# A change to a kernel

A Trainium2 kernel in Tile for eight cores. Each change is traced through the code before it is run; then its result is given, and at the end why.

## The inputs

From the reference program:

~~~python
D_MODEL = 1024
BATCH = 1
SEQ = 256
DEPTH = 1
DEC_BATCH = 1
DEC_SEQ = 256
PAST_LEN = 128
GRID_W = 64
NA_HEADS = 8
NA_HEAD_DIM = 64
NA_WIDTH = NA_HEADS * NA_HEAD_DIM
NA_ROWS = 8
NA_COLS = 16
NA_KEY_COLS = 2 * NA_COLS
SG_WIDTH = 512
SG_GROUPS = 4
SG_GROUP_DIM = SG_WIDTH // SG_GROUPS
SG_CHUNK = 128
CV_WIDTH = 512
CV_KERNEL = 31
IN_WIDTH = 3 * NA_WIDTH + 2 * SG_WIDTH + 2 * CV_WIDTH
SPLIT_POINTS = (NA_WIDTH, 2 * NA_WIDTH, 3 * NA_WIDTH, 3 * NA_WIDTH + SG_WIDTH,
                3 * NA_WIDTH + 2 * SG_WIDTH, 3 * NA_WIDTH + 2 * SG_WIDTH + CV_WIDTH)
N_BRANCH = 3
N_EXPERTS = 16
N_GROUPS = 4
EXPERTS_PER_GROUP = N_EXPERTS // N_GROUPS
TOP_K = 2
EXPERT_FF = 512
ALPHA = (2 * DEPTH) ** 0.25
BETA = (8 * DEPTH) ** -0.25
LN_EPS = 1e-5
NEG_INF = -1e30
kernel_name = "hybrid_na_sgmlp_conv_moe_encoder"
~~~

The reference program's inputs, by name, type and shape, before any split over the cores:

~~~text
x_prompt: bfloat16 [1, 256, 1024]
x_sample: bfloat16 [1, 256, 1024]
emb_ln_g: bfloat16 [1024]
emb_ln_b: bfloat16 [1024]
w_in: bfloat16 [1, 1024, 3584]
b_in: bfloat16 [1, 3584]
w_gate: bfloat16 [1, 1024, 3072]
b_gate: bfloat16 [1, 3072]
rpb: bfloat16 [1, 8, 15, 31]
w_a_o: bfloat16 [1, 512, 1024]
sg_ln_g: bfloat16 [1, 512]
sg_ln_b: bfloat16 [1, 512]
w_s: bfloat16 [1, 4, 128, 128]
b_s: bfloat16 [1, 4, 128]
w_b_o: bfloat16 [1, 512, 1024]
conv_w: bfloat16 [1, 31, 512]
conv_b: bfloat16 [1, 512]
cv_ln_g: bfloat16 [1, 512]
cv_ln_b: bfloat16 [1, 512]
w_c_o: bfloat16 [1, 512, 1024]
w_o: bfloat16 [1, 1024, 1024]
b_o: bfloat16 [1, 1024]
ln1_g: bfloat16 [1, 1024]
ln1_b: bfloat16 [1, 1024]
w_router: bfloat16 [1024, 16]
b_router: bfloat16 [16]
w_e1: bfloat16 [1, 16, 1024, 512]
w_e3: bfloat16 [1, 16, 1024, 512]
w_e2: bfloat16 [1, 16, 512, 1024]
ln2_g: bfloat16 [1, 1024]
ln2_b: bfloat16 [1, 1024]
~~~

## The kernel

This version passes the check below. Parts that the changes do not touch are left out, as marked.

~~~python
import numpy as np
import ml_dtypes
import concourse.bass as bass
import concourse.tile as tile
from concourse import mybir
from concourse.libnrt import (
    PhysicalAddress,
    get_dma_mask_from_physical,
    logical_to_physical_core_id,
)
from concourse.kernels.custom_comms.operand import DstId, remote_transfer
BF = mybir.dt.bfloat16
F32 = mybir.dt.float32
F16 = mybir.dt.float16
U32 = mybir.dt.uint32
ACT = mybir.ActivationFunctionType
ALU = mybir.AluOpType
AX = mybir.AxisListType
ENG = mybir.EngineType
ALPHA = 2.0 ** 0.25
EPS = 1e-5
NEG = -1e30
# ... lines 23 to 42 left out
def routes(arm, targets, per):
    src = arm.pa.phys
    base = arm.logical - arm.logical % 8
    phys = [
        logical_to_physical_core_id(base + t, arm.node_id_4, trn_type="TRN2")
        for t in targets
    ]
    reach = [get_dma_mask_from_physical(src, p) for p in phys]
    order = sorted(range(len(targets)), key=lambda j: bin(reach[j]).count("1"))
    taken, masks = 0, {}
    for j in order:
        free = reach[j] & ~taken
        mine = [e for e in range(16) if free >> e & 1][:per]
        assert len(mine) == per, (src, phys[j], hex(free))
        masks[j] = mine
        for e in mine:
            taken |= 1 << e
    return [(PhysicalAddress.from_phys(phys[j]), masks[j]) for j in range(len(targets))]
def mask_of(engines):
    return sum(1 << e for e in engines)
def kernel(tc, ins, outs):
    nc = tc.nc
    pe, dve, act, pool, sp = nc.tensor, nc.vector, nc.scalar, nc.gpsimd, nc.sync
    def w(name):
        return ins[name]
# ... lines 68 to 93 left out
    ):
        _n = [0]
        def t(shape, dt=BF, name=None, tag=""):
            _n[0] += 1
            return sb.tile(shape, dt, name=f"{name or 't'}_{_n[0]}", tag=tag)
        def ps(shape, dt=F32, pl=None):
            _n[0] += 1
            return (pl or psA).tile(shape, dt, name=f"ps_{_n[0]}", tag="ps")
        SR = t([128, 8, 8], F32, "SR")
        Fcs = t([128, 4, 512], F16, "Fcs")
        Fa = t([128, 4, 256], F16, "Fa")
        mgr = [t([128, 4, 64], F16, f"mgr{m}") for m in range(2)]
        xat = t([128, 2, 8, 256], F16, "xat")
        xa = [xat[:, n] for n in range(2)]
        fin = t([128, 8, 512], BF, "fin")
        gt = t([64, 8, 3], F32, "gt")
        yrt = t([128, 4096], BF, "yr")
        yr = [
            yrt[:, 8 * a : 8 * a + 8 * n].rearrange("p (r f) -> p r f", r=8)
            for a, n in ((0, 256), (256, 128), (384, 128))
        ]
        big = t([128, 8192], BF, "big")
        cn = t([128, 8, 2], F32, "cn")
        with tc.collective(
            replica_groups=[list(range(8))],
            shared_outs=[SR[:], Fcs[:], Fa[:], mgr[0][:], mgr[1][:], xat[:], gt[:], yrt[:], fin[:], big[:], cn[:]],
            sems=17,
        ) as cc:
            s_t, s_c, s_a, s_m, s_m1, s_x, s_g, s_y0, s_y1, s_f0, s_f1, s_x2, s_y2, s_n, s_z, s_h0, s_h1 = cc.sems
            with tc.manual_schedule():
                CB = t([128, 768], BF, "CB")
                CFb = t([128, 194], BF, "CFb")
                CF = t([128, 194], F32, "CF")
# ... lines 127 to 139 left out
                W = {n: t([128, 8, 128], BF, "W" + n, "W" + n) for n in ("q", "k", "v", "u", "s", "a", "g")}
                Wgt = [t([128, 8, 256], BF, f"Wgt{b}", f"Wgt{b}") for b in range(3)]
                RE = t([16, 128], BF, "RE")
                RA = t([39, 128], BF, "RA")
                RB = t([11, 128], BF, "RB")
                RC = t([16, 128], BF, "RC")
                ROWS = t([14, 512], BF, "ROWS")
# ... lines 147 to 150 left out
                WO = big[:].rearrange("p (k f) -> p k f", k=8)
# ... lines 152 to 156 left out
                def row(name, width=128):
                    a = w(name)
                    a = a[0] if len(a.shape) == 2 else a[:]
                    return a.rearrange("(k p) -> k p", p=width)
                def load_wo(k, n):
                    sp.dma_start(
                        out=WO[:, k : k + n, :],
                        in_=w("w_o")[0, 128 * k : 128 * (k + n), :].rearrange("(k p) f -> p k f", p=128),
                    )
                names = ("emb_ln_g", "emb_ln_b", "b_o", "ln1_g", "ln1_b", "ln2_g", "ln2_b")
                col = {"q": 0, "k": 512, "v": 1024, "u": 1536, "s": 2048, "a": 2560, "g": 3072}
                def load_row(n):
                    j = names.index(n)
                    sp.dma_start(out=ROWS[2 * j : 2 * j + 2, :], in_=row(n, 512))
                def load_x(m):
                    sp.dma_start(out=Wx[m][:], in_=w(f"w_{m}_o")[0].rearrange("(s p) f -> p s f", p=128))
                for arm in tc.SwitchCoreId([ENG.SP], n=128):
                    me = arm.logical % 8
                    i = me % 4
                    xb = w("x_prompt") if me < 4 else w("x_sample")
                    def load_w(n):
                        c0 = col[n] + 128 * i
                        sp.dma_start(
                            out=W[n][:],
                            in_=w("w_in")[0, :, c0 : c0 + 128].rearrange("(k p) f -> p k f", p=128),
                        )
                    def load_t7(h):
                        base = w("rpb")[0, h, 4:11, :]
                        sp.dma_start(
                            out=T7[64 * h : 64 * h + 64, :, :],
                            in_=bass.AP(
                                tensor=base.tensor, offset=base.offset - 48, ap=[[1, 64], [31, 7], [1, 64]]
                            ),
                        )
                    def load_bgate(br):
                        c0 = br * 1024 + 256 * i
                        sp.dma_start(
                            out=RB[2 * br : 2 * br + 2, :],
                            in_=w("b_gate")[0, c0 : c0 + 256].rearrange("(m p) -> m p", p=128),
                        )
                    def load_rb(r_, n):
                        sp.dma_start(out=RB[r_ : r_ + 1, :], in_=w(n)[0] if n == "b_s" else w(n)[:, :])
                    def load_wgt(br):
                        c0 = br * 1024 + 256 * i
                        sp.dma_start(
                            out=Wgt[br][:],
                            in_=w("w_gate")[0, :, c0 : c0 + 256].rearrange("(k p) f -> p k f", p=128),
                        )
                    def load_xo(h):
                        sp.dma_start(
                            out=xo[h * 64 : h * 64 + 64, :],
                            in_=xb[0, 64 * i : 64 * i + 64, h * 512 : h * 512 + 512],
                        )
                    sp.dma_start(out=xin[0][:, 0:512], in_=xb[0, 0:128, 0:512])
                    sp.dma_start(out=xin[0][:, 512:1024], in_=xb[0, 0:128, 512:1024])
                    sp.dma_start(out=xin[1][:], in_=xb[0, 128:256, :])
                    sp.dma_start(out=CB[:], in_=const_bf[:, :])
                    sp.dma_start(out=RE[0:8, :], in_=row("emb_ln_g"))
                    sp.dma_start(out=RE[8:16, :], in_=row("emb_ln_b"))
                    sp.dma_start(out=RA[0:31, :], in_=w("conv_w")[0])
                    load_w("a")
                    sp.dma_start(
                        out=RA[31:38, :],
                        in_=w("b_in")[0, :].rearrange("(s j p) -> j s p", s=7, p=128)[i],
                    )
                    sp.dma_start(out=RA[38:39, :], in_=w("conv_b")[:, :])
                    load_w("g")
                    load_w("s")
                    sp.dma_start(out=wsr[:], in_=w("w_s")[0, 0])
                    load_w("u")
                    load_bgate(0)
                    load_w("q")
                    load_t7(0)
                    load_bgate(1)
                    load_t7(1)
                    load_w("k")
                    load_bgate(2)
                    load_wgt(2)
                    load_rb(6, "cv_ln_g")
                    load_w("v")
                    load_x("c")
                    load_rb(7, "cv_ln_b")
                    load_rb(8, "sg_ln_g")
                    load_xo(0)
                    load_xo(1)
                    sp.dma_start(out=CFb[:], in_=const_f[:, :])
                    load_rb(9, "sg_ln_b")
                    load_rb(10, "b_s")
                    load_row("emb_ln_g")
                    load_row("emb_ln_b")
                def load_e(tiles, name, e, ks=slice(None)):
                    sp.dma_start(
                        out=tiles[e][:, ks], in_=w(name)[0, e].rearrange("(k p) f -> p k f", p=128)[:, ks]
                    )
                def hold(dst, src, eng=pool):
                    eng.tensor_copy(dst, src)
                mhalf = t([128, 4], F32, "mhalf")
                hp = t([128, 286], F16, "hp")
                wz = t([128, 128], BF, "wz")
                dve.memset(wz[:], 0.0)
                pool.memset(mhalf[:], -0.5)
                none8 = t([64, 8], F32, "none8")
                pool.memset(none8[:], -1.0)
                pool.memset(hp[:], 0.0)
                mkb = t([64, 9, 2], BF, "mkb")
                pool.memset(mkb[:], 0.0)
                pool.memset(onf[:], 1.0)
                eps1 = t([128, 1], F32, "eps1")
                pool.memset(eps1[:], EPS)
                epsc = t([128, 2], F32, "epsc")
                pool.memset(epsc[:, 0:1], 0.0)
                pool.memset(epsc[:, 1:2], EPS * 512.0)
                def rstd_of(var_ap, n):
                    ve = t([128, n], F32, "ve")
                    dve.tensor_scalar(ve[:], var_ap, EPS, None, op0=ALU.add)
                    r = t([128, n], F32, "rstd")
                    pool.tensor_tensor(r[:], ve[:], mhalf[:, 0:n], op=ALU.pow)
                    return r
                def pick(lo, n, rows):
                    return ident[0:rows, lo : lo + 1].broadcast_to([rows, n])
                def warm(n, wide=False):
                    pw = ps([128, 512])
                    for _ in range(n):
                        if wide:
                            pe.matmul(pw[:], lhsT=wz[:], rhs=CB[:, 0:512], start=True, stop=True)
                        else:
                            pe.matmul(pw[:, 0:128], lhsT=wz[:], rhs=wz[:], start=True, stop=True)
                def proj(n):
                    o = ps([128, 256])
                    for j, k in enumerate((0, 1, 5, 2, 6, 3, 7, 4)):
                        pe.matmul(o[:], lhsT=W[n][:, k, :], rhs=xT[:, k, :], start=(j == 0), stop=(j == 7))
                    return o
                def send_quad(*sends):
                    for arm in tc.SwitchCoreId([ENG.Pool], n=128):
                        me = arm.logical % 8
                        q0 = me // 4 * 4
                        to = routes(arm, [q0 + j for j in range(4)], 4)
                        for src, dst, sem in sends:
                            cc.remote_dma_fused(
                                [
                                    remote_transfer(
                                        dst_ids=[DstId(rid=pa.rid, pnc=pa.pnc)],
                                        dma_engine_mask=mask_of(en),
                                        remote_sem=sem.sem,
                                        src=src(j),
                                        dst=dst[:, me % 4, :],
                                    )
                                    for j, (pa, en) in enumerate(to)
                                ]
                            )
                def arrived(dst, sem, inc=16):
                    cc.wait_inc(sem, inc, acquire=[dst])
                def pair_sum(pq, part, j, n):
                    pe.matmul(pq[:], lhsT=pairavg, rhs=part, start=(j == 0), stop=(j == n - 1))
                def rstd_pair(pq):
                    m = t([128, 1], F32)
                    dve.tensor_copy(m[:], pq[:, 0:1])
                    ve = t([128, 1], F32)
                    dve.scalar_tensor_tensor(
                        ve[:], m[:], m[:], pq[:, 1:2], op0=ALU.mult, op1=ALU.subtract, reverse1=True
                    )
                    r = t([128, 1], F32)
                    pool.tensor_tensor(r[:], ve[:], mhalf[:, 0:1], op=ALU.pow)
                    return m, r
                def sum_sq(src, dst):
                    junk = t([128, 512], BF, "junk", "xg_")
                    act.activation(junk[:, 0 : src.shape[-1]], src, ACT.Square, accum_out=dst)
                hv = {}
                def spread(n, scale=1.0, pool_=None):
                    j = names.index(n)
                    ph = ps([128, 512], F32, pool_ or psB)
                    for h in range(2):
                        pe.matmul(
                            ph[64 * h : 64 * h + 64, :], lhsT=pick(2 * j + h, 64, 14), rhs=ROWS[:],
                            start=True, stop=True,
                        )
                    hv[n] = t([128, 512], F32, n, f"hv{j % 5}")
                    act.activation(hv[n][:], ph[:], ACT.Copy, scale=scale)
                warm(48)
                ident16 = t([128, 128], F16, "ident16")
# ... lines 337 to 346 left out
                def x_stats(T, h):
                    dve.bn_stats(st0[T][:, h, :], xin[T][:, h * 512 : h * 512 + 512])
                def x_rstd(T):
                    dve.bn_aggr(mv0[T][:], st0[T][:])
                    return rstd_of(mv0[T][:, 1:2], 1)
                def x_norm(T, r):
                    dve.tensor_scalar(
                        xh[T][:], xin[T][:], mv0[T][:, 0:1], r[:], op0=ALU.subtract, op1=ALU.mult
                    )
# ... lines 356 to 358 left out
                def x_transpose(T):
                    ts = slice(T * 128, T * 128 + 128)
                    for k in (4, 5, 6, 7, 0, 1, 2, 3) if T == 0 else (0, 1, 2, 3, 5, 6, 7, 4):
                        if k < 4:
                            dst = tpA[:, k, ts]
                        elif T == 0:
                            dst = tpB[0][:, k - 4, :]
                        else:
                            dst = tpD[:] if k == 4 else tpB[1][:, k - 5, :]
                        pe.transpose(dst, xh[T][:, k * 128 : k * 128 + 128], ident16[:])
                def x_drain_act(T):
                    for k in range(4 + T, 8):
                        act.activation(
                            xT[:, k, T * 128 : T * 128 + 128], tpB[T][:, k - 4 - T, :], ACT.Identity,
                            bias=embb[:, k : k + 1], scale=embg[:, k : k + 1],
                        )
                def x_drain_dve():
                    for k in range(5):
                        dve.tensor_scalar(
                            xT[:, k, :] if k < 4 else xT[:, k, 128:256], tpA[:, k, :] if k < 4 else tpD[:],
                            embg[:, k : k + 1], embb[:, k : k + 1], op0=ALU.mult, op1=ALU.add,
                        )
# ... lines 381 to 390 left out
                PA = t([128, 39], F32, "PA")
# ... lines 392 to 397 left out
                x_drain_dve()
                pool.tensor_copy(idf[:], ident)
                cw = PA[:, 0:31]
                bcf = PA[:, 31:38]
                bq8 = t([128, 1], F32, "bq8")
                bg2 = t([128, 1], F32, "bg2")
                pool.tensor_scalar(bg2[:], bcf[:, 6:7], 0.5, None, op0=ALU.mult)
                pool.tensor_scalar(bq8[:], bcf[:, 0:1], 0.125, None, op0=ALU.mult)
                NP = 21
                dg = yrt[:, 0 : NP * 128].rearrange("p (k c) -> p k c", c=128)
                for k in range(NP):
                    if k % 3 == 2:
                        pool.tensor_scalar(dg[:, k, :], ident, cw[:, k : k + 1], None, op0=ALU.mult)
                    elif k % 4 == 0:
                        act.mul(dg[:, k, :], ident, cw[:, k : k + 1])
                    else:
                        dve.tensor_scalar(dg[:, k, :], ident, cw[:, k : k + 1], None, op0=ALU.mult)
                pool.tensor_tensor(
                    T7[:], T7[:], maskn.unsqueeze(1).broadcast_to([128, 7, 64]), op=ALU.add
                )
                pa_ = proj("a")
                pg_ = proj("g")
                thg = t([128, 256], F32, "thg")
                act.activation(thg[:], pg_[:], ACT.Tanh, bias=bg2[:], scale=0.5)
                ah = t([128, 256], F32, "ah")
                dve.tensor_scalar(ah[:], pa_[:], bcf[:, 5:6], 0.5, op0=ALU.add, op1=ALU.mult)
# ... lines 424 to 437 left out
                gvT = t([128, 256], F16, "gvT")
                act.activation(gvT[:], pvs[:], ACT.Gelu_apprx_tanh, bias=bcf[:, 4:5], scale=1.0)
                gv = t([128, 2, 128], F16, "gv")
                ST = t([128, 4, 2], F32, "ST")
                def own_stats(j, src):
                    st = t([128, 6], F32)
                    dve.bn_stats(st[:], src)
                    return lambda: dve.bn_aggr(ST[:, j, :], st[:])
                pc = [ps([128, 128]) for _ in range(2)]
# ... lines 447 to 459 left out
                ug = t([128, 256], F32, "ug")
                act.activation(ug[:], pu[:], ACT.Gelu_apprx_tanh, bias=bcf[:, 3:4], scale=1.0)
                for T in range(2):
                    for j in range(2):
# ... lines 464 to 486 left out
                )
                cc.wait_inc(s_t, inc, acquire=[SR[:]])
                hold(Wgt[0][0:1, 0, 0:1], ST[0:1, 0, 0:1])
                hold(Wgt[1][0:1, 0, 0:1], ST[0:1, 0, 0:1])
# ... lines 491 to 509 left out
                def gate_part(br, m):
                    pz = ps([128, 256])
                    def part(lo, hi):
                        for k in range(lo, hi):
                            pe.matmul(
                                pz[:], lhsT=Wgt[br][:, k, m * 128 : m * 128 + 128], rhs=xT[:, k, :],
                                start=(k == 0), stop=(k == 7),
                            )
                    j = br * 2 + m
                    def drain():
                        act.activation(tg[:, br, m, :], pz[:], ACT.Tanh, bias=PH[:, j : j + 1], scale=0.5)
                    return part, drain
                def gate_mm(br, m):
                    part, drain = gate_part(br, m)
                    part(0, 8)
                    return drain
# ... lines 526 to 528 left out
                PB = t([128, 11], F32, "PB")
# ... lines 530 to 553 left out
                P_ = {}
                rsum = t([128, 4], F32, "rsum")
                def soft(T, h):
                    s_ = scs[T, h]
                    nm = t([128, 1], F32)
                    dve.tensor_reduce(nm[:], s_[:], axis=AX.X, op=ALU.max, negate=True)
                    Pe = t([128, 256], F16)
                    j = TH.index((T, h))
                    act.activation(
                        Pe[:], s_[:], ACT.Exp, bias=nm[:], scale=1.0, accum_out=rsum[:, j : j + 1]
                    )
                    P_[T, h] = Pe
                TH = [(0, 0), (0, 1), (1, 0), (1, 1)]
                for T in range(2):
                    scores(T)
                PH = t([128, 8], F32, "PH")
# ... lines 570 to 590 left out
                RR = t([128, 128], F32, "RR")
# ... lines 592 to 633 left out
                def normalise(h):
                    dve.reciprocal(rinv[:, 2 * h : 2 * h + 2], rsum[:, 2 * h : 2 * h + 2])
                    for j in (2 * h, 2 * h + 1):
                        Pb[TH[j]] = t([128, 256], F16)
                        dve.tensor_scalar(Pb[TH[j]][:], P_[TH[j]][:], rinv[:, j : j + 1], None, op0=ALU.mult)
# ... lines 639 to 660 left out
                for T in range(2):
# ... lines 662 to 667 left out
                    PT = t([128, 2, 2, 128], F16)
# ... lines 669 to 754 left out
                PC = t([128, 16], F32, "PC")
# ... lines 756 to 787 left out
                pq1 = psB.tile([128, 2], F32, name="pq1", tag="ps")
# ... lines 789 to 807 left out
                pl = psA.tile([64, 16], F32, name="plog", tag="ps")
                def logits(n):
                    for c in ((0,), (1, 2, 3))[n]:
                        for h in range(2):
                            pe.matmul(
                                pl[:], lhsT=y1T[:, c, h * 64 : h * 64 + 64], rhs=wrg[:, h * 4 + c, :],
                                start=(c == 0 and h == 0), stop=(c == 3 and h == 1),
                            )
                def turn(n):
                    ptr = ps([128, 2, 128])
                    for c in range(2):
                        pe.transpose(ptr[:, c, :], y1[:, (2 * n + c) * 128 : (2 * n + c) * 128 + 128], identf)
                    (act.copy if n else dve.tensor_copy)(y1T[:, 2 * n : 2 * n + 2, :], ptr[:])
# ... lines 821 to 835 left out
                def send_x(n):
                    yc = t([128, 256], F16, f"yc{n}")
                    dve.tensor_scalar(
                        yc[:], y1[:, n * 256 : n * 256 + 256], m1, r1[:], op0=ALU.subtract, op1=ALU.mult
                    )
                    sem = (s_x, s_x2)[n]
                    inc = cc.remote_dma_broadcast_einops(xa[n], yc[:], remote_sem=sem, repeat="R p f -> S p R f")
                    return xa[n], sem, inc
# ... lines 844 to 884 left out
                )
                inc = cc.remote_dma_broadcast_einops(gt[:], gate[:], remote_sem=s_g, rearrange="R p S f -> S p R f")
                sent1 = send_x(1)
                arrived(gt[:], s_g, inc)
                arrived(*sent0)
                arrived(*sent1)
                hold(E3w[0][0:1, 4, 0:1], gate[0:1, 0, 0:1])
                load_e(E3w, "w_e3", 0, slice(4, 8))
                hold(E1w[1][0:1, 0, 0:1], gate[0:1, 0, 0:1])
                load_e(E1w, "w_e1", 1)
                hold(E3w[1][0:1, 0, 0:1], gate[0:1, 0, 0:1])
                load_e(E3w, "w_e3", 1)
                for e in range(2):
                    hold(E2w[e][0:1, 0, 0:1], gate[0:1, 0, 0:1])
                    load_e(E2w, "w_e2", e)
                dve.tensor_scalar(mkb[:, 0:8], gt[:, :, 0:2], 0.0, None, op0=ALU.is_gt)
                pp = ps([128, 9, 2], F32, psB)
                pe.matmul(pp[:], lhsT=trid[0:64, :], rhs=mkb[:], start=True, stop=False)
# ... lines 903 to 911 left out
                for R in range(8):
                    for e in range(2):
                        eng = pool if e and R in (3, 5, 7) else dve
                        eng.tensor_scalar(
                            Pm[:, R, e, :], iota1, qs[:, R, e : e + 1], None, op0=ALU.is_equal
                        )
# ... lines 918 to 920 left out
                gtb = t([64, 8, 2], F16, "gtb")
                pool.tensor_tensor(rden[:], gt[:, :, 2], none8[:], op=ALU.pow)
                pool.tensor_tensor(
                    gtb[:], gt[:, :, 0:2], rden[:].unsqueeze(2).broadcast_to([64, 8, 2]), op=ALU.mult
                )
                dgt = t([64, 2, 8, 64], F16, "dgt")
                for e in range(2):
                    pool.tensor_tensor(
                        dgt[:, e],
                        ident16[0:64, 0:64].unsqueeze(1).broadcast_to([64, 8, 64]),
# ... lines 931 to 935 left out
                xg = t([128, 8, 256], F16, "xg", "Wgt2")
                for cs in ((0, 1), (2,), (3,)):
                    pgs = {(c, h): ps([128, 256]) for c in cs for h in range(2)}
                    for R in range(8):
                        for c in cs:
                            for h in range(2):
                                hs = slice(h * 64, h * 64 + 64)
                                lo = c % 2 * 128
                                pe.matmul(
                                    pgs[c, h][:], lhsT=xa[c // 2][hs, R, lo : lo + 128],
                                    rhs=Pm[hs, R].rearrange("p e s -> p (e s)"),
                                    start=(R == 0), stop=(R == 7),
                                )
                    for c in cs:
                        dve.tensor_scalar(
                            xg[:, c, :], pgs[c, 0][:], PC[:, c : c + 1], PC[:, 8 + c : 9 + c],
# ... lines 952 to 954 left out
                        act.activation(
                            xg[:, d, :], pgs[c, 1][:], ACT.Identity, bias=PC[:, 8 + d : 9 + d], scale=PC[:, d : d + 1]
                        )
                PTm = t([128, 2, 512], F16, "PTm", "Wg")
                def transpose_slots(e):
                    ptp = ps([128, 512], F32, psB)
                    for R in range(8):
                        pe.matmul(
                            ptp[:, R * 64 : R * 64 + 64], lhsT=Pm[0:64, R, e, :], rhs=dgt[:, e, R, :],
                            start=True, stop=True,
                        )
                    dve.tensor_scalar(PTm[:, e, :], ptp[:], 0.5, None, op0=ALU.mult)
# ... lines 967 to 978 left out
                dve.tensor_copy(cti[:], cadj[:])
                inc = cc.remote_dma_broadcast_einops(cn[:], cadj[:], remote_sem=s_n, repeat="R p f -> S p R f")
                cc.wait_inc(s_n, inc, acquire=[cn[:]])
                Yt = t([128, 2, 2, 512], BF, "Yt", "Wgt1")
                hTs = []
                for e in range(2):
# ... lines 985 to 987 left out
                    def hidden(wt, pt_, m, js):
                        for j in js:
                            pe.matmul(
                                pt_[:, m, :], lhsT=wt[:, ks[j], m * 128 : m * 128 + 128],
                                rhs=xg[:, ks[j], e * 128 : e * 128 + 128], start=(j == 0), stop=(j == 7),
                            )
# ... lines 994 to 1001 left out
                    th = t([128, 4, 128], F32, "th", f"xin{e}")
                    act.activation(th[:], p1[:], ACT.Tanh, scale=0.5)
                    sl = t([128, 4, 128], F32, "sl", f"xh{e}")
                    dve.scalar_tensor_tensor(sl[:], th[:], 1.0, p1[:], op0=ALU.add, op1=ALU.mult)
# ... lines 1006 to 1008 left out
                    if e == 0:
                        z1 = t([128, 512], F32, "z1", "Wk")
                        dve.scalar_tensor_tensor(z1[:], y1[:], m1, hv["ln1_g"][:], op0=ALU.subtract, op1=ALU.mult)
                        x1 = t([128, 512], F32, "x1", "Wu")
                        dve.scalar_tensor_tensor(x1[:], z1[:], r1[:], hv["ln1_b"][:], op0=ALU.mult, op1=ALU.add)
                dum2 = t([128, 1], F32, "dum2")
                act.activation(dum2[:], onf[:, 0:1], ACT.Sqrt)
                pieces = ((0, 256), (256, 128), (384, 128))
                def second(n, e):
                    lo, wd = pieces[n]
                    pY = ps([128, 2, wd])
                    for m in range(4):
                        pe.matmul(
                            pY[:], lhsT=hTs[e][:, m, :],
                            rhs=E2w[e][:, m, :].rearrange("p (h f) -> p h f", h=2)[:, :, lo : lo + wd],
                            start=(m == 0), stop=(m == 3),
                        )
                    if e == 0:
                        dve.tensor_copy(Yt[:, e, :, lo : lo + wd], pY[:])
                    else:
                        act.copy(Yt[:, e, :, lo : lo + wd], pY[:])
                def combine(n):
                    lo, wd = pieces[n]
                    yp = t([128, 8, wd], BF, f"yp{n}", ("Wgt0", "Wxc", "Wxb")[n])
                    q = 512 // wd
                    for j, S in enumerate(range(0, 8, q)):
                        pm = ps([128, q, wd])
                        for s in range(q):
                            for e in range(2):
                                for h in range(2):
                                    pe.matmul(
                                        pm[64 * h : 64 * h + 64, s, :],
                                        lhsT=PTm[:, e, (S + s) * 64 : (S + s) * 64 + 64],
                                        rhs=Yt[:, e, h, lo : lo + wd], start=(e == 0), stop=(e == 1),
                                    )
                        if j % 2 == 0:
                            dve.tensor_copy(yp[:, S : S + q, :], pm[:])
                        else:
                            act.copy(yp[:, S : S + q, :], pm[:])
                    sem = (s_y0, s_y1, s_y2)[n]
                    inc = cc.remote_dma_broadcast_einops(
                        yr[n], yp[:], remote_sem=sem, rearrange="R p S f -> S p R f"
                    )
                    return yr[n], sem, inc
                y2 = t([128, 512], F32, "y2", "Ws")
                sts = t([128, 2, 3], F32, "sts")
                pq2 = psB.tile([128, 1], F32, name="pq2", tag="ps")
                def collect(n):
                    lo, wd = pieces[n]
                    cs = slice(lo, lo + wd)
                    py2 = ps([128, wd])
                    for R in range(8):
                        pe.matmul(py2[:], lhsT=ident, rhs=yr[n][:, R, :], start=(R == 0), stop=(R == 7))
                    dve.scalar_tensor_tensor(
                        y2[:, cs], py2[:], 1.0, x1[:, cs], op0=ALU.mult, op1=ALU.add, accum_out=sts[:, 0, n : n + 1]
                    )
                    sum_sq(y2[:, cs], sts[:, 1, n : n + 1])
                def slots_to_rows(Pj, e):
                    ptp = ps([128, 512], F32, psB)
                    for R in range(8):
                        pe.matmul(
                            ptp[:, R * 64 : R * 64 + 64], lhsT=Pj[0:64, R, :], rhs=dgt[:, e, R, :],
                            start=True, stop=True,
                        )
                    return ptp
                def chunk(e, a, b, drain):
                    qj = t([128, 8], F32, "qj")
                    dve.tensor_scalar(qj[:], qs[:, :, e], a, b, op0=ALU.mult, op1=ALU.add)
                    Pj = t([128, 8, 128], F16, "Pj", "xT")
                    for R in range(8):
                        dve.tensor_scalar(Pj[:, R, :], iota1, qj[:, R : R + 1], None, op0=ALU.is_equal)
                    pg = [ps([128, 512]) for _ in range(2)]
                    for R in range(8):
                        for h in range(2):
                            hs = slice(h * 64, h * 64 + 64)
                            pe.matmul(
                                pg[h][:], lhsT=Pj[hs, R, :], rhs=xat[hs, :, R, :], start=(R == 0), stop=(R == 7)
                            )
                    ptp = slots_to_rows(Pj, e)
                    xs = t([128, 2, 512], F16, "xs", "Wxc")
                    dve.tensor_copy(xs[:, 0], pg[0][:])
                    act.copy(xs[:, 1], pg[1][:])
                    xj = t([128, 8, 128], F16, "xj", "Wgt2")
                    for h in range(2):
# ... lines 1093 to 1095 left out
                        for c in range(4):
# ... lines 1097 to 1102 left out
                            else:
                                act.activation(
                                    xj[:, d, :], pt[:, c, :], ACT.Identity, bias=PC[:, 8 + d : 9 + d],
                                    scale=PC[:, d : d + 1],
                                )
                    drain(ptp)
# ... lines 1109 to 1112 left out
                    th = t([128, 512], F32, "th", "xin0")
                    act.activation(th[:], p1[:], ACT.Tanh, scale=0.5)
                    sl = t([128, 512], F32, "sl", "xh0")
                    dve.scalar_tensor_tensor(sl[:], th[:], 1.0, p1[:], op0=ALU.add, op1=ALU.mult)
                    hs_ = t([128, 512], BF, "hs", "hT0")
                    dve.tensor_tensor(hs_[:], sl[:], p3[:], op=ALU.mult)
                    pth = ps([128, 4, 128], BF)
# ... lines 1120 to 1124 left out
                def spill(e):
# ... lines 1126 to 1129 left out
                    def add_rows(ptp):
                        dve.scalar_tensor_tensor(PTm[:, d, :], ptp[:], 0.5, PTm[:, d, :], op0=ALU.mult, op1=ALU.add)
                    hj = chunk(e, -1.0, 257.0, add_rows)
                    Yj = t([128, 2, 512], F32, "Yj", "Wgt0")
                    for h in range(2):
                        pY = ps([128, 512])
                        for m in range(4):
                            pe.matmul(
                                pY[:], lhsT=hj[:, m, :], rhs=E2w[e][:, m, h * 512 : h * 512 + 512],
                                start=(m == 0), stop=(m == 3),
                            )
                        act.activation(Yj[:, h, :], pY[:], ACT.Copy, scale=mk[:, 0:1])
                        dve.scalar_tensor_tensor(
                            Yt[:, d, h, :], Yt[:, d, h, :], mk[:, 1:2], Yj[:, h, :], op0=ALU.mult, op1=ALU.add
                        )
                    act.activation(mk[:, 0:1], mk[:, 0:1], ACT.Sqrt)
                for n, e in ((0, 0), (0, 1), (1, 0), (2, 0), (1, 1), (2, 1)):
                    second(n, e)
                spr = nc.values_load(
                    spi[0:1, 0:1], engines=[ENG.PE, ENG.DVE, ENG.Activation], min_val=-128, max_val=128
                )
                with tc.If(spr != 0):
                    with tc.If(spr > 0):
                        spill(0)
                    with tc.If(spr < 0):
                        spill(1)
                sent = []
                for n in range(3):
                    sent.append(combine(n))
                    if n == 1:
                        cni = t([128, 1], mybir.dt.int32, "cni")
                        dve.tensor_reduce(cni[:], cn[:].rearrange("p r e -> p (r e)"), axis=AX.X, op=ALU.max)
                for a in sent:
                    arrived(*a)
                warm(8)
                def norm2(y, pq, pm, tz, to):
                    z = t([128, 512], F32, "z2", tz)
                    ob = t([128, 512], BF, "ob", to)
                    m = t([128, 1], F32)
                    dve.tensor_reduce(m[:], pm[:], axis=AX.X, op=ALU.add)
                    m2 = t([128, 1], F32)
                    act.activation(m2[:], m[:], ACT.Square)
                    e = t([128, 1], F32)
                    act.activation(e[:], pq[:], ACT.Identity, bias=eps1[:])
                    sd = t([128, 1], F32)
                    act.activation(sd[:], m2[:], ACT.Sqrt, bias=e[:], scale=-1.0)
                    dve.scalar_tensor_tensor(
                        z[:], y[:], m[:], hv["ln2_g"][:], op0=ALU.subtract, op1=ALU.mult
                    )
                    rs = t([128, 1], F32)
                    dve.reciprocal(rs[:], sd[:])
                    for n in range(2):
                        cs = slice(256 * n, 256 * n + 256)
                        dve.scalar_tensor_tensor(
                            ob[:, cs], z[:, cs], rs[:], hv["ln2_b"][:, cs], op0=ALU.mult, op1=ALU.add
                        )
                    return ob
                for n in range(3):
                    collect(n)
                pm2 = psA.tile([128, 3], F32, name="pm2", tag="ps")
                for n in range(2):
                    pair_sum(pq2, sts[:, 1, n : n + 1], n, 3)
                pair_sum(pm2, sts[:, 0, :], 0, 1)
                pair_sum(pq2, sts[:, 1, 2:3], 2, 3)
                ob = norm2(y2, pq2, pm2, "Wa", "ob")
                def send_out(ob, dst, sems):
                    for arm in tc.SwitchCoreId([ENG.Pool], n=128):
                        me = arm.logical % 8
                        if me == 0:
                            for n, sem in enumerate(sems):
                                cc.wait_inc(sem, 56, acquire=[dst[:, :, 256 * n : 256 * n + 256]])
                            continue
                        ((pa, en),) = routes(arm, [0], 8)
                        for n, sem in enumerate(sems):
                            cs = slice(256 * n, 256 * n + 256)
                            cc.remote_dma_fused(
                                [
                                    remote_transfer(
                                        dst_ids=[DstId(rid=pa.rid, pnc=pa.pnc)],
                                        dma_engine_mask=mask_of(en),
                                        remote_sem=sem.sem,
                                        src=ob[:, cs],
                                        dst=dst[:, me, cs],
                                    )
                                ]
                            )
                def store_out(ob, src, eng, kind):
                    for arm in tc.SwitchCoreId([kind], n=128):
                        if arm.logical % 8 == 0:
                            for h in range(2):
                                eng.dma_start(
                                    out=outs[0][0, 0:64, h * 512 : h * 512 + 512], in_=ob[h * 64 : h * 64 + 64, :]
                                )
                            for n in range(2):
                                for h in range(2):
                                    for b in range(2):
                                        r0 = 1 - b
                                        c0 = h * 512 + n * 256
                                        eng.dma_start(
                                            out=outs[b][0, 64 * r0 : 256, c0 : c0 + 256].rearrange(
                                                "(r p) f -> p r f", p=64
                                            ),
                                            in_=src[h * 64 : h * 64 + 64, 4 * b + r0 : 4 * b + 4, n * 256 : n * 256 + 256],
                                        )
                send_out(ob, fin, (s_f0, s_f1))
                store_out(ob, fin, sp, ENG.SP)
                most = nc.values_load(
                    cni[0:1, 0:1], engines=[ENG.PE, ENG.DVE, ENG.Activation, ENG.Pool], min_val=0, max_val=512
                )
                ypx = yrt[:].rearrange("p (r f) -> p r f", r=8)
                yx = big[:, 0:4096].rearrange("p (r f) -> p r f", r=8)
                fin2 = big[:, 4096:8192].rearrange("p (r f) -> p r f", r=8)
                def more(e, j):
                    PTj = t([128, 512], F16, "PTj", "Wg")
                    hj = chunk(
                        e, 1.0, -128.0 * j, lambda ptp: dve.tensor_scalar(PTj[:], ptp[:], 0.5, None, op0=ALU.mult)
                    )
                    Yj = t([128, 2, 512], BF, "Yj", "Wgt1")
                    for h in range(2):
                        pY = ps([128, 512])
                        for m in range(4):
                            pe.matmul(
                                pY[:], lhsT=hj[:, m, :], rhs=E2w[e][:, m, h * 512 : h * 512 + 512],
                                start=(m == 0), stop=(m == 3),
                            )
                        dve.tensor_copy(Yj[:, h, :], pY[:])
                    for S in range(8):
                        pm = ps([128, 512])
                        for h in range(2):
                            pe.matmul(
                                pm[64 * h : 64 * h + 64, :], lhsT=PTj[:, S * 64 : S * 64 + 64], rhs=Yj[:, h, :],
                                start=True, stop=True,
                            )
                        dve.tensor_tensor(ypx[:, S, :], pm[:], ypx[:, S, :], op=ALU.add)
                with tc.If(most > 128):
                    dve.memset(yrt[:], 0.0)
                    for e in range(2):
                        ct = nc.values_load(
                            cti[0:1, e : e + 1], engines=[ENG.PE, ENG.DVE, ENG.Activation], min_val=0, max_val=512
                        )
                        with tc.If(ct > 128):
                            more(e, 1)
                            with tc.If(ct > 256):
                                more(e, 2)
                                with tc.If(ct > 384):
                                    more(e, 3)
                    inc = cc.remote_dma_broadcast_einops(yx, ypx, remote_sem=s_z, rearrange="R p S f -> S p R f")
                    cc.wait_inc(s_z, inc, acquire=[yx])
                    px = ps([128, 512])
                    for R in range(8):
                        pe.matmul(px[:], lhsT=ident, rhs=yx[:, R, :], start=(R == 0), stop=(R == 7))
                    y2x = t([128, 512], F32, "y2x", "Wu")
                    stx = t([128, 2], F32, "stx")
                    dve.scalar_tensor_tensor(
                        y2x[:], px[:], 1.0, y2[:], op0=ALU.mult, op1=ALU.add, accum_out=stx[:, 0:1]
                    )
                    sum_sq(y2x[:], stx[:, 1:2])
                    pmx = ps([128, 1], F32, psB)
                    pair_sum(pmx, stx[:, 0:1], 0, 1)
                    pqx = ps([128, 1], F32, psB)
                    pair_sum(pqx, stx[:, 1:2], 0, 1)
                    obx = norm2(y2x, pqx, pmx, "Wk", "Wv")
                    send_out(obx, fin2, (s_h0, s_h1))
                    store_out(obx, fin2, pool, ENG.Pool)
~~~

## The check

Each version is built for the chip and then run in the instruction-level simulator with its race detector on. The run must end, and the outputs must be finite and agree with the reference within bounds. A version can fail by a data race, a semaphore race, a deadlock, NaN or inf, wrong values, a read of memory that it has not written, or a refusal by the build. The simulator fills memory that was never written with NaN and refuses most reads of bytes that still belong to an earlier tile. Tile gives a tile its slot at its first write; tiles of one tag take their slots in the order in which the code first writes them, while other ready work may be reordered; a deadlock over slots is found when the kernel is built.

## Change 1, to the kernel above

~~~diff
--- before.py
+++ after.py
@@ -261,8 +261,6 @@
                 mkb = t([64, 9, 2], BF, "mkb")
                 pool.memset(mkb[:], 0.0)
                 pool.memset(onf[:], 1.0)
-                eps1 = t([128, 1], F32, "eps1")
-                pool.memset(eps1[:], EPS)
                 epsc = t([128, 2], F32, "epsc")
                 pool.memset(epsc[:, 0:1], 0.0)
                 pool.memset(epsc[:, 1:2], EPS * 512.0)
@@ -1053,6 +1051,7 @@
                 y2 = t([128, 512], F32, "y2", "Ws")
                 sts = t([128, 2, 3], F32, "sts")
                 pq2 = psB.tile([128, 1], F32, name="pq2", tag="ps")
+                pair_sum(pq2, epsc[:, 1:2], 0, 4)
                 def collect(n):
                     lo, wd = pieces[n]
                     cs = slice(lo, lo + wd)
@@ -1168,11 +1167,9 @@
                     m = t([128, 1], F32)
                     dve.tensor_reduce(m[:], pm[:], axis=AX.X, op=ALU.add)
                     m2 = t([128, 1], F32)
-                    act.activation(m2[:], m[:], ACT.Square)
-                    e = t([128, 1], F32)
-                    act.activation(e[:], pq[:], ACT.Identity, bias=eps1[:])
+                    pool.tensor_scalar(m2[:], m[:], m[:], -1.0, op0=ALU.mult, op1=ALU.mult)
                     sd = t([128, 1], F32)
-                    act.activation(sd[:], m2[:], ACT.Sqrt, bias=e[:], scale=-1.0)
+                    act.activation(sd[:], pq[:], ACT.Sqrt, bias=m2[:])
                     dve.scalar_tensor_tensor(
                         z[:], y[:], m[:], hv["ln2_g"][:], op0=ALU.subtract, op1=ALU.mult
                     )
@@ -1187,10 +1184,10 @@
                 for n in range(3):
                     collect(n)
                 pm2 = psA.tile([128, 3], F32, name="pm2", tag="ps")
-                for n in range(2):
-                    pair_sum(pq2, sts[:, 1, n : n + 1], n, 3)
+                pair_sum(pq2, sts[:, 1, 0:1], 1, 4)
                 pair_sum(pm2, sts[:, 0, :], 0, 1)
-                pair_sum(pq2, sts[:, 1, 2:3], 2, 3)
+                for n in range(1, 3):
+                    pair_sum(pq2, sts[:, 1, n : n + 1], n + 1, 4)
                 ob = norm2(y2, pq2, pm2, "Wa", "ob")
                 def send_out(ob, dst, sems):
                     for arm in tc.SwitchCoreId([ENG.Pool], n=128):
@@ -1221,17 +1218,21 @@
                                     out=outs[0][0, 0:64, h * 512 : h * 512 + 512], in_=ob[h * 64 : h * 64 + 64, :]
                                 )
                             for n in range(2):
-                                for h in range(2):
-                                    for b in range(2):
-                                        r0 = 1 - b
-                                        c0 = h * 512 + n * 256
-                                        eng.dma_start(
-                                            out=outs[b][0, 64 * r0 : 256, c0 : c0 + 256].rearrange(
-                                                "(r p) f -> p r f", p=64
-                                            ),
-                                            in_=src[h * 64 : h * 64 + 64, 4 * b + r0 : 4 * b + 4, n * 256 : n * 256 + 256],
-                                        )
+                                for b in range(2):
+                                    r0 = 1 - b
+                                    eng.dma_start(
+                                        out=outs[b][0, 64 * r0 : 256, :].rearrange(
+                                            "(r p) (h n f) -> n h p r f", p=64, h=2, n=2
+                                        )[n],
+                                        in_=src[:, 4 * b + r0 : 4 * b + 4, 256 * n : 256 * n + 256].rearrange(
+                                            "(h p) r f -> h p r f", h=2
+                                        ),
+                                    )
                 send_out(ob, fin, (s_f0, s_f1))
+                for d in (SR, Fcs, Fa, *mgr, cn, gt):
+                    sp.keepalive_nop([sp.lower_ap(d[0:1, 0, :])])
+                for d in (*xa, *yr):
+                    sp.keepalive_nop([sp.lower_ap(d[0:1, 0, :])])
                 store_out(ob, fin, sp, ENG.SP)
                 most = nc.values_load(
                     cni[0:1, 0:1], engines=[ENG.PE, ENG.DVE, ENG.Activation, ENG.Pool], min_val=0, max_val=512
@@ -1287,7 +1288,8 @@
                     pmx = ps([128, 1], F32, psB)
                     pair_sum(pmx, stx[:, 0:1], 0, 1)
                     pqx = ps([128, 1], F32, psB)
-                    pair_sum(pqx, stx[:, 1:2], 0, 1)
+                    pair_sum(pqx, epsc[:, 1:2], 0, 2)
+                    pair_sum(pqx, stx[:, 1:2], 1, 2)
                     obx = norm2(y2x, pqx, pmx, "Wk", "Wv")
                     send_out(obx, fin2, (s_h0, s_h1))
                     store_out(obx, fin2, pool, ENG.Pool)
~~~

### Trace

1. The diff, in order.
   - `eps1` and its memset on `pool` are removed (one SBUF column).
   - `pair_sum(pq2, epsc[:, 1:2], 0, 4)` is added right after `pq2` is made: psB, tag "ps", F32 [128,1]. The first write of `pq2` moves ahead of the `second` calls, the `spill` branch and `combine`.
   - `norm2`: the Square and Identity steps on `act` become one `pool.tensor_scalar`; Sqrt now reads `pq` directly with `bias=m2[:]`.
   - The `pq2` sums are renumbered 1, 2, 3 of 4, with `pm2` written after the first.
   - `store_out`: the `h` loop is folded into one DMA for each (n, b).
   - `sp.keepalive_nop` is added on SR, Fcs, Fa, both mgr, cn, gt, both xa, three yr, before `store_out`.
   - `pqx` gets `epsc[:, 1:2]` as index 0 of 2, and `stx[:, 1:2]` as index 1.

2. Removal of `eps1`. Its only printed reader was `act.activation(e[:], pq[:], ACT.Identity, bias=eps1[:])`, removed in the same diff. `rstd_of` takes the constant `EPS`; `rstd_pair` takes none. No printed line is left with the name.

3. Bytes of `epsc[:, 1:2]`. `pool.memset(epsc[:, 1:2], EPS * 512.0)` writes all 128 partitions in the opening phase, under that name. PE reads it much later, and Tile orders the read after the write. Both `epsc` and the earlier operand `sts` are F32, so the new matmul has the operand types of the passing ones: F32 into an F32 PSUM tile, N = 1.

4. Is the value right? Each token has halves in partitions p and 64 + p, 512 features each. `norm2` uses the sum of the `pm` columns as the mean over 1024, so `pairavg` adds the pair and divides by 1024. The eps term gives (EPS·512 + EPS·512)/1024 = EPS. Then `pq` = E[y²] + EPS, where formerly EPS came from the Identity step.

5. Flags on `pq2`, by hand. Index 0 of 4: start=True, stop=False, bits of the bank cleared and EPS written. Index 1: `sts[:, 1, 0:1]`, neither flag. Then `pm2` with `0, 1`: start and stop, in another tile. The loop `for n in range(1, 3)` gives index 2, then index 3 with stop=True. Three sums and one eps, none twice.
   Could the `pm2` start, or the many starts in `second`, `combine` and `warm`, clear the bits of `pq2` while its group is open? The Trainium skill, on PSUM, says a starting matmul clears the whole 2 KiB bank in its quadrants. PSUM tiles are padded to one bank, and two live tiles do not share a bank. The open group therefore keeps its bits, across the If block too.

6. The earlier first write makes `pq2` hold a psB bank from before `second` until the Sqrt in `norm2`. Can another psB tile starve? Between those points the printed psB user is `slots_to_rows`: `ptp = ps([128, 512], F32, psB)`, called by `chunk` from `spill`. Its reader is `drain(ptp)`, so it lives through the hidden lines of `chunk` that stand ahead of that call. In `spill`, `pq2` plus `ptp` need two slots.
   The buffer count of psB is in left-out lines. `pmx` and `pqx` are two psB tiles written one after the other, both read in `norm2`, which suits two slots but does not prove two: the reduce of `pmx` does not depend on `pqx`. With one slot this would be a deadlock at build; no printed line sets one. Where `pt` in `chunk` lives is also left out. The item remains open as a risk.

7. `more` also calls `chunk`, but after the Sqrt that ends `pq2`; its pressure on psB is unchanged.

8. `pool.tensor_scalar(m2[:], m[:], m[:], -1.0, op0=ALU.mult, op1=ALU.mult)`: m·m·(−1) = −m². Operands are F32 [128,1] in SBUF, so the rule that GpSimd cannot touch PSUM is met. Pointer scalars on `pool` appear in `dg` building (`cw[:, k : k + 1]`). `m` is written by DVE, read by Pool, and `m2` then read by ACT; Tile tracks each edge.

9. `act.activation(sd[:], pq[:], ACT.Sqrt, bias=m2[:])`: sqrt(pq − m²) = sqrt(var + EPS). Before it was sqrt(−m² + pq + EPS). Same value; the argument is positive apart from rounding far below the variance. ACT may read PSUM. `pq` is complete, since the last matmul with stop precedes the read.

10. `pqx`: index 0 of 2 starts with eps, index 1 stops. Had the eps term been omitted, obx would lose EPS; it is present. `pmx` is one column and reduces to itself.

11. New store, n = 0, b = 0: r0 = 1. Out is rows 64..255, `(r p) (h n f) -> n h p r f`, r = 3, p = 64, f = 256, taken at n: shape [2, 64, 3, 256]. In is `src[:, 1:4, 0:256]` split to h p r f: [2, 64, 3, 256]. Element (h, p, r, f) goes from partition 64h + p, slot 1 + r, to row 64(1 + r) + p, column 512h + f. The old line wrote the same. n = 1, b = 1: r0 = 0, slots 4..7, rows 0..255, columns 512h + 256 + f. Rows 0..63 of outs[0] still come from `ob`. The whole output is covered once.

12. Is the source pattern legal? The Trainium skill, on DMA, warns that an SBUF pattern whose non-leading dim steps whole partitions is mis-addressed. Here h steps 64 partitions and p, the second dim, steps 1. The two are exactly contiguous: 2 × 64 with step 64 and 1 is one run of 128 partitions. If the pattern is folded to that run, dim 0 carries all partitions; if it is lowered as written, the warning applies. Printed lines do not show the lowering. By flat indexing the result is the intended one, as step 11 shows. The destination cannot fold (512, 1024, 65536, 1), so it has four dims. This is the riskiest new operand, a risk of refusal or misplacement.

13. Keepalives. Every index `d[0:1, 0, :]` suits a three-dim view: SR [128,8,8], Fcs [128,4,512], gt [64,8,3], xa [128,8,256], yr [128,8,256 or 128]. All were filled by remote writes and acquired earlier, for example `arrived(gt[:], s_g, inc)` and `for a in sent: arrived(*a)`. SP holds no work that those arrivals still await: its loads were issued before. Could `dve.memset(yrt[:], 0.0)` overtake them? It is a write after a tracked read, so it waits for SP. That wait ends, because SP only needs data already arrived. No cycle forms.

14. Semaphores: `send_out` still has core 0 wait 56 on each of s_f0 and s_f1, seven senders at 8. The changed code adds no remote increment.

15. Weighing. Arithmetic, group flags and coverage of the outputs all close. Two items rest on unseen facts: the psB slot count with `pq2` held over `spill`, and the lowering of the split partition dim. Neither is shown to fail. The riskiest access is the source `(h p) r f -> h p r f`, closed as far as the lines allow by h and p forming one run of 128 partitions. The forecast is a pass, with the residue mostly on a build refusal or a slot deadlock.

Verdict before the run: it passes the check (chance of passing: 64 in 100).

### Result

The version deadlocked.

~~~text
concourse.bass_interp.DeadlockException: Deadlock detected!
Tile ps_288_6476 (needed by I-6442, BassTileConditionalBlock from kernel.py::1150) is waiting for a slot of tag 'ps' of pool 'psB' (bufs=2); only 1 of that tag's slots is held (by pq2_6392), but this control-flow block can't start until as many are free as its body uses.
If the tiles on a line above must be live at the same time, raise bufs= for their tag or give some of them another tag.
Core 0, ins I-6669, InstMatmult from kernel.py::1037 deadlocked waiting for instruction I-6658, InstTensorScalarPtr from kernel.py::1141 to complete in instruction I-6669
Core 0, ins I-6669, InstMatmult from kernel.py::1037 deadlocked waiting for instruction I-6619, InstTensorScalarPtr from kernel.py::1130 to complete in instruction I-6669
Core 0, ins I-6669, InstMatmult from kernel.py::1037 deadlocked waiting for instruction I-6660, InstMatmult from kernel.py::1136 to start in instruction I-6669
Core 0, ins I-6669, InstMatmult from kernel.py::1037 deadlocked waiting for instruction I-6548, InstMatmult from kernel.py::1136 to start in instruction I-6669
Core 0, ins I-6669, InstMatmult from kernel.py::1037 deadlocked waiting for instruction I-6442, BassTileConditionalBlock from kernel.py::1150 to start in instruction I-6669
Core 0, ins I-6670, InstMatmult from kernel.py::1037 deadlocked waiting for instruction I-6665, InstTensorScalarPtr from kernel.py::1141 to complete in instruction I-6670
Core 0, ins I-6670, InstMatmult from kernel.py::1037 deadlocked waiting for instruction I-6619, InstTensorScalarPtr from kernel.py::1130 to complete in instruction I-6670
Core 0, ins I-6670, InstMatmult from kernel.py::1037 deadlocked waiting for instruction I-6669, InstMatmult from kernel.py::1037 to start in instruction I-6670
Core 0, ins I-6670, InstMatmult from kernel.py::1037 
~~~

## Trying a fix

The message says that ps_288_6476 waits for a psB slot although only pq2_6392 holds one of bufs=2. The waiting instruction is I-6442, the block of kernel.py::1150, which is `with tc.If(spr != 0):`. The block starts only when every psB slot its body uses is free, so here it needs both. The printed body takes psB for `ptp` in `slots_to_rows`, which both `spill` calls reach through `chunk`. The added `pair_sum(pq2, epsc[:, 1:2], 0, 4)` gives pq2 its slot before the block, and its last reader is the Sqrt in `norm2`, behind it. The matmuls of line 1037, in `combine`, wait for the block and for its lines 1130, 1136 and 1141; the message is cut after I-6670. The eps matmul must follow the block while remaining the group's start. Directly before `sent = []` keeps it earliest.

~~~diff
--- before.py
+++ after.py
@@ -1052,5 +1052,4 @@
                 sts = t([128, 2, 3], F32, "sts")
                 pq2 = psB.tile([128, 1], F32, name="pq2", tag="ps")
-                pair_sum(pq2, epsc[:, 1:2], 0, 4)
                 def collect(n):
                     lo, wd = pieces[n]
@@ -1153,4 +1152,5 @@
                     with tc.If(spr < 0):
                         spill(1)
+                pair_sum(pq2, epsc[:, 1:2], 0, 4)
                 sent = []
                 for n in range(3):
~~~

Both psB slots can be free when the block starts, and `pq2` takes one afterwards. From there to `norm2` the printed lines, `combine`, `warm` and `collect`, use psA, and the `most` block comes after the Sqrt. The four-part sum keeps its flags and order; `pmx` and `pqx` need two slots as before. The remaining risk is the folded `store_out` source with its split partition dimension, and the keepalives, which the deadlock may have hidden. Chance of passing: 84 in 100.

The patched version was refused by the build.

~~~text
ValueError: Unable to balance aps with more than 3 dims for APs out_0 and fin_7_109 with shapes [2, 64, 3, 256] and [2, 64, 3, 256]; aps [[512, 2], [1024, 64], [65536, 3], [1, 256]] and [[262144, 2], [4096, 64], [512, 3], [1, 256]]
Generated at kernel.py:1223
ant_traceback:   File "test.py", line 546, in test_kernel
_ret = kernel(tc, ins, outs)
File "kernel.py", line 1236, in kernel
store_out(ob, fin, sp, ENG.SP)
File "kernel.py", line 1223, in store_out
eng.dma_start(
I-7125:  SP DMACopy wait:S[DMAHW4_88]>=112 wait:S[collective_9_88]>=56 out=[sym_ap(out_0)] in=[sym_ap(fin_7_109)] queue=qSPDynamicHW mode=Copy oob_is_err=True cce_op=AluOpType.bypass single_packet=False ant_dge_precooked=False  update:S[DMAHW4_88]+=16 layer=timed_kernel
~~~

### A second try, on top of the first

The deadlock is gone, and a second fault that it hid now shows. The build refuses I-7125, the SP copy that `store_out` issues at kernel.py:1223. The folded store has shape [2, 64, 3, 256] on both sides. In SBUF its two outer dims, steps 262144 and 4096 with counts 2 and 64, form one run of 128 partitions, because 64 × 4096 = 262144. In out_0 the steps 512 and 1024 do not join, nor does 65536 with either, so four dims stay and the balancing of more than three fails. The `"(r p) (h n f) -> n h p r f"` lines brought this in. For b = 1 four slots replace three, with the same four dims, and the call for `fin2` has the same form. A repair must take `h` out of the operand. A loop over `h` serves every call, keeps one partition dim and keeps each half `n` apart.

~~~diff
--- before.py
+++ after.py
@@ -1219,14 +1219,14 @@
                                 )
                             for n in range(2):
-                                for b in range(2):
-                                    r0 = 1 - b
-                                    eng.dma_start(
-                                        out=outs[b][0, 64 * r0 : 256, :].rearrange(
-                                            "(r p) (h n f) -> n h p r f", p=64, h=2, n=2
-                                        )[n],
-                                        in_=src[:, 4 * b + r0 : 4 * b + 4, 256 * n : 256 * n + 256].rearrange(
-                                            "(h p) r f -> h p r f", h=2
-                                        ),
-                                    )
+                                for h in range(2):
+                                    for b in range(2):
+                                        r0 = 1 - b
+                                        c0 = h * 512 + n * 256
+                                        eng.dma_start(
+                                            out=outs[b][0, 64 * r0 : 256, c0 : c0 + 256].rearrange(
+                                                "(r p) f -> p r f", p=64
+                                            ),
+                                            in_=src[h * 64 : h * 64 + 64, 4 * b + r0 : 4 * b + 4, n * 256 : n * 256 + 256],
+                                        )
                 send_out(ob, fin, (s_f0, s_f1))
                 for d in (SR, Fcs, Fa, *mgr, cn, gt):
~~~

Each store now has three dims, [64, 3, 256] or [64, 4, 256], with the partitions in dim 0 alone, so the balancing has nothing to refuse, for `fin` and `fin2` alike. The eight stores cover the same rows and columns as in the passing kernel. The eps sums, the Pool step in `norm2` and the keepalives stay. What is left is a fault of theirs that shows only in the run, such as a race or a wrong value; none is visible in the printed lines. Chance of passing: 90 in 100.

The patched version passed the check.

The run confirms the build and the simulated outputs with both repairs; the patched version was not run on a chip. The patch cures both faults and gives up the folded stores. No run tested the keepalives alone. "The eps matmul must follow the block" is too strong: the message also names a larger `bufs` and another tag. "A repair must take `h` out of the operand" is too strong as well: a loop over `r` would also leave three dims, with the source's 128 partitions left unsplit in dim 0. "Each store now has three dims" is false for the two `ob` stores.

## Why change 1 failed

The deciding rule comes from the first message: a control-flow block needs all of a tag's slots that the tiles first written in its body use free together, on top of those held across it. Before the change, `pq2` was first written in the sums behind `collect`, after the block, so it held nothing when the block started.

The second rule concerns the shape of a DMA. The build could not balance the two sides beyond three dims. In SBUF, `h` and `p` form one run of 128 partitions by their steps, though the message still lists them as two dims, and `p` (4096) and `r` (512) stay apart. In the output, `h` (512) and `p` (1024) would join only with `h` inside `p`, since 2 × 512 = 1024, and `p` and `r` (65536) only with `r` outside `p`, since 64 × 1024 = 65536. The SBUF side allows neither join. As written, the output side keeps four dims. The old loop over `h` protected the store: each DMA had only `p`, `r` and `f`.

On a chip. The build stops while the instructions are being ordered, so no program exists and nothing reaches a chip.

The trace in hindsight. Step 6 found the longer life of `pq2` and then counted "`pq2` plus `ptp` need two slots", as for straight-line code. It did not ask what the block needs as a whole. Printed code showed `pq2` written before `with tc.If(spr != 0):`, read after it, and `spill` called at two places inside with psB's `ptp`. That the body needs both slots is confirmed by the message.

Step 15 therefore had the right place but closed with "Neither is shown to fail". Step 5's bank argument about `pq2` stands, but it does not touch slots.

Step 12 named a refusal as a risk and counted four dims at the destination. It treated the fold of the source to one run as the way out, but did not fit the two sides to one another: joining `h` and `p` in SBUF, with `h` outside, does not help when they stay apart in that order in the output. The first try's run showed the refusal. The patched version passed with step 13's keepalives in place.

To carry over. When a tile that a Tile If block's body does not use is first written ahead of the block and last read behind it, add the tile's slot to all the slots of its tag that the block's body uses, and compare with that tag's `bufs`, since the block starts only when the body's slots are free together. When DMAs are folded into one, count on each side the dims that remain after that side's own joins, and keep each side to three, with the SBUF partitions in dim 0 alone.
